# A change to a kernel

A Trainium2 kernel in raw Bass. Each change is traced through the code before it is run; then its result is given, and at the end why.

## The inputs

From the reference program:

~~~python
D_MODEL = 2048
BATCH = 1
SEQ = 256
DEPTH = 1
N_MEM = 256
D_MIX = 2 * D_MODEL
D_SSD = D_MIX // 2
D_SC = D_MIX - D_SSD
SSD_HEADDIM = 64
SSD_HEADS = D_SSD // SSD_HEADDIM
SSD_GROUPS = 4
SSD_STATE = 128
SSD_CONV = 4
SSD_CHUNK = 256
D_XBC = D_SSD + 2 * SSD_GROUPS * SSD_STATE
DT_MIN = 1e-3
DT_MAX = 1e-1
SC_CONV = 3
SC_GROUPS = 16
XA_HEADS = 4
XA_HEADDIM = 128
D_XA = XA_HEADS * XA_HEADDIM
D_FF = ((8 * D_MODEL + 3 * 256 - 1) // (3 * 256)) * 256
NORM_EPS = 1e-5
D_IN_PROJ = D_SSD + D_XBC + SSD_HEADS + 3 * D_SC
IN_SPLITS = [D_SSD,
             D_SSD + D_XBC,
             D_SSD + D_XBC + SSD_HEADS,
             D_SSD + D_XBC + SSD_HEADS + D_SC,
             D_SSD + D_XBC + SSD_HEADS + 2 * D_SC]
CHUNK = 64
Q_BLOCK = 128
HEAD_DIM = 64
N_HEADS_DIFF = D_MODEL // (4 * HEAD_DIM)
N_HEADS_SB = D_MODEL // (4 * HEAD_DIM)
N_HEADS_CH = D_MODEL // (4 * HEAD_DIM)
DIFF_WIDTH = N_HEADS_DIFF * 2 * HEAD_DIM
SB_WIDTH = N_HEADS_SB * HEAD_DIM
def setup_inputs(seed=0):
    out = dict(first_inputs(seed))
    for name, value in second_inputs(seed + 1).items():
        if name != "x":
            out[name + "_2"] = value
    return out
def setup_inputs(seed=0):
    import zlib
    import numpy as np
    out = dict(_drawn_inputs(seed))
    spreads = {}
    factors = {'d_skip': 6.176,
     'ssd_norm': 3.839,
     'sc_norm': 4.28,
     'mem_norm': 8.0,
     'norm_xa': 8.0,
     'norm_ffn': 4.111,
     'lambda_q2_2': 8.0,
     'lambda_k2_2': 7.822,
     'diff_subln_2': 2.747,
     'sb_norm_2': 2.841,
     'ch_norm_2': 2.889,
     'conv_b_2': 7.018,
     'lambda_q1_2': 64.0,
     'lambda_k1_2': 8.0,
     'ffn_norm_2': 3.43}
    for name, (base, spread) in spreads.items():
        noise = np.random.default_rng([zlib.crc32(name.encode()), seed]).standard_normal(out[name].shape)
        drawn = base * np.exp(spread * noise) if base else spread * noise
        out[name] = jnp.asarray(drawn.astype(out[name].dtype))
    for name, factor in factors.items():
        out[name] = (out[name] * factor).astype(out[name].dtype)
    return out
~~~

## The kernel

This version passes the check below. Parts that the changes do not touch are left out, as marked.

~~~python
from contextlib import ExitStack
import numpy as np
import concourse.bass as bass
from concourse import mybir
F32 = mybir.dt.float32
F32R = mybir.dt.float32r
ALU = mybir.AluOpType
ACT = mybir.ActivationFunctionType
AX = mybir.AxisListType.X
P = 128
T = 256
BLK = 128
SUB = 8 * BLK
UNIT = 2 * SUB
NRAW = 3
# ... lines 16 to 29 left out
    _o += _w
# ... lines 31 to 36 stand in the diff
        out[name] = (at, w)
        at += w
    return out, at
C1OFF, NC1 = offsets(C1)
# ... lines 41 to 53 stand in the diff
    def play(self, e):
        seen = {}
        for waits, fn, sem in self.todo:
            need = {}
            for s, v in waits:
# ... lines 59 to 66 left out
            if sem is not None:
                ins.then_inc(sem, 1)
class Pool:
    def __init__(self, bufs):
        self.free = [(b, ()) for b in bufs]
    def get(self):
        return self.free.pop(0)
    def put(self, buf, *toks):
        self.free.append((buf, toks))
# ... lines 76 to 79 left out
        self.free = ()
# ... lines 81 to 84 left out
def build(nc, d, out):
    ctx = ExitStack()
    with ctx:
        def sb(name, shape, dt=F32):
            return ctx.enter_context(nc.sbuf_tensor(name, shape, dt))
        def sem(name):
            return ctx.enter_context(nc.semaphore(name))
# ... lines 92 to 94 left out
        X = sb("X", [P, 16 * T])
        H = Operand(sb("H", [P, 2, 16 * T], F32R))
# ... lines 97 to 99 left out
        AR = sb("AR", [P, 17152])
        PS = ctx.enter_context(nc.psum_tensor("PS", [P, 8, 512], F32))
        pe, act, dve, pool, sp = (Engine(sem(n)) for n in ("s_pe", "s_act", "s_dve", "s_pool", "s_sp"))
        s_w = [sem(f"s_w{i}") for i in range(NRAW)]
        s_x = [sem(f"s_x{i}") for i in range(4)]
        s_c, s_v, s_m, s_c2, s_g, s_h, s_out = (sem(n) for n in ("s_c", "s_v", "s_m", "s_c2", "s_g", "s_h", "s_out"))
# ... lines 106 to 111 left out
        SM = AR[:, g1:g1 + 512]
# ... lines 113 to 120 left out
        ident, tri = cst("ident"), cst("tri")
# ... lines 122 to 129 stand in the diff
        hi_tok, lo_tok, done = {}, {}, {}
        state = {"load": 0, "split": 0, "blk": 0}
        def load():
# ... lines 133 to 137 left out
            waits = (lo_tok[2 * (u - NRAW) + 1],) if u >= NRAW else ()
            sp.dma(raw[:, u % NRAW, :], d[name][i], s_w[u % NRAW], *waits)
        def split():
# ... lines 141 to 151 left out
                            hi_tok[s], landed, *used)
# ... lines 153 to 166 stand in the diff
        def mm(out_, l, r, start, stop, *waits, sig=False):
            return pe(lambda e: e.matmul(out_, l, r, start=start, stop=stop), *waits, sig=sig)
        def block(width, outs, pairs, first, last, waits):
            b = state["blk"]
            s, o = b // 8, (b % 8) * BLK
            state["blk"] = b + width
            ws = (hi_tok[s], lo_tok[s]) + tuple(waits)
# ... lines 174 to 176 left out
            for n, (out_, (xh, xl)) in enumerate(zip(outs, pairs)):
                ops = [(wh, xh), (wh, xl), (wl, xh)] if width == 1 else [(xh, wh), (xl, wh), (xh, wl)]
                for i, (l, r) in enumerate(ops):
                    sig = i == 2 and n == len(outs) - 1 and (end or last)
                    tok = mm(out_, l, r, first and i == 0, last and i == 2, *(ws if n == i == 0 else ()), sig=sig)
# ... lines 182 to 187 stand in the diff
            bank, free = acc.get()
            for m in range(n):
                for k in range(K):
                    tok = block(1, [bank[:, m * T:(m + 1) * T]], [(op.hi(k0 + k), op.lo(k0 + k))], k == 0, k == K - 1,
                                op.tok[k0 + k] + (free if k == 0 else ()))
            return bank, tok
# ... lines 194 to 200 left out
        def halves(op, k, n, src, *waits):
            hi, lo = op.hi(k, n), op.lo(k, n)
            a = act(lambda e: e.activation(hi, src, ACT.Copy), *waits, *op.free)
            b = dve(lambda e: e.tensor_tensor(lo, src, hi.bitcast(F32), ALU.subtract), a, *waits, *op.free)
# ... lines 205 to 207 left out
        def root(dst, ms, scale, eps, *waits):
            a = act(lambda e: e.activation(dst, ms, ACT.Ln, bias=eps, scale=scale), *waits)
            return a, act(lambda e: e.activation(dst, dst, ACT.Exp, scale=-0.5), a)
        class Sum:
# ... lines 212 to 214 left out
            def add(self, src, *waits):
                if self.tok is None:
                    self.tok = act(lambda e: e.activation(self.buf, src, ACT.Square), *waits, *self.w)
                    return self.tok
                q, w = tmp.get()
                a = act(lambda e: e.activation(q, src, ACT.Square), *waits, *w)
                self.tok = pool(lambda e: e.tensor_tensor(self.buf, self.buf, q, ALU.add), a, self.tok)
                tmp.put(q, self.tok)
                return a
# ... lines 224 to 231 stand in the diff
                t = mm(bank[:, 0:T], ones, s.buf[:, T:2 * T], False, True, sig=True)
                if self.cols is not None:
                    for i in range(2):
                        mm(bank[:, T + i:T + i + 1], s.buf[:, i * P:(i + 1) * P], ones[:, 0:1], True, False)
                        t = mm(bank[:, T + i:T + i + 1], s.buf[:, T + i * P:T + (i + 1) * P], ones[:, 0:1], False, True,
                               sig=True)
                    root(self.cols, bank[:, T:T + 2], 1.0 / 2048, self.eps, t)
                a, self.ok = root(self.r, bank[:, 0:T], 1.0 / 2048, self.eps, t, *self.free)
                misc.put(bank, a)
                tmp.put(s.buf, t)
# ... lines 242 to 249 left out
        def times(dst, src, r, *waits):
            return dve(lambda e: e.tensor_tensor(two(dst), two(src), both(r), ALU.mult), *waits)
        def gained(op, k, src, gain, *waits):
            hi, lo, g = op.hi(k), op.lo(k), col(gain, k) if isinstance(gain, str) else gain[:, k:k + 1]
            a = act(lambda e: e.activation(hi, src, ACT.Copy, scale=g), *waits, *op.free)
            b = dve(lambda e: e.scalar_tensor_tensor(lo, src, g, hi.bitcast(F32), ALU.mult, ALU.subtract), a, *waits, *op.free)
# ... lines 256 to 260 left out
        for _ in range(NRAW):
            load()
        C_OK, V_OK = (s_c, 16), (s_v, 16)
        dve(None, V_OK, sig=False)
        act(None, V_OK, sig=False)
# ... lines 266 to 275 left out
        RN, RSQ, RN2 = AR[:, 16896:17152], SM[:, 224:480], SM[:, 224:480]
        sx = Sum()
        nx = Norm(sx, col("eps5"), RN)
        def first_squares():
            for k in range(0, 16, 2):
                sx.add(xt(k, 2), (s_x[k // 4], 16))
# ... lines 282 to 293 stand in the diff
            last = w[width - 1]()
            if bias is None:
                t = dve(lambda e: e.tensor_scalar(dst[:, 0:T], src[:, 0:T], last, None, ALU.mult), *waits)
            else:
                t = dve(lambda e: e.tensor_scalar(dst[:, 0:T], src[:, 0:T], last, bias, ALU.mult, ALU.add), *waits)
            for sh in range(1, width):
                wi = w[width - 1 - sh]()
                t = dve(lambda e, sh=sh, wi=wi: e.scalar_tensor_tensor(
                    dst[:, sh:T], src[:, 0:T - sh], wi, dst[:, sh:T], ALU.mult, ALU.add), t)
            return t
# ... lines 304 to 310 stand in the diff
            misc.put(bank, a1)
            for i in range(2):
                c = dve(lambda e, i=i: e.scalar_tensor_tensor(
                    v[:, i * T:(i + 1) * T], v[:, i * T:(i + 1) * T], col("sc_norm", 2 * j + i), q[:, i * T:(i + 1) * T],
                    ALU.mult, ALU.mult), rt, vt)
            tmp.put(q, c)
            tmp.put(v, halves(Y, 2 * j, 2, v, c))
# ... lines 318 to 328 stand in the diff
            for i in range(2):
                vt = conv(v[:, i * T:(i + 1) * T], u[:, i * T:(i + 1) * T],
                          lambda n, i=i, j=j: col("sc_conv_w", n * 16 + 2 * j + i), None, (c,) + w, 3)
            tmp.put(u, vt)
            vt = times(v, v, RN, vt)
# ... lines 334 to 340 stand in the diff
            t = times(u, bank, RN, t, *w)
            acc.put(bank, t)
# ... lines 343 to 347 left out
            a = act(lambda e: e.activation(dst if dst is not None else q, q, ACT.Silu), ct, *waits)
            if dst is not None:
                tmp.put(q, a)
            return q, a
        for i in range(4):
            _, bc_tok = xbc(16 + 2 * i, Z[:, i * 512:(i + 1) * 512], None)
# ... lines 354 to 359 stand in the diff
                t = mm(bank[:, 256:384], BM[:, g * T + 128:(g + 1) * T], CM_[:, g * T + 128:(g + 1) * T], True, True, sig=True)
# ... lines 361 to 367 stand in the diff
        arow = SM[:, 128:160]
        adt = SM[:, 160:224]
        ssd_ready = []
        def dt_task():
# ... lines 372 to 374 left out
            c = dve(lambda e: e.tensor_tensor(xv, bdt[0:32, 0:T], RN[0:32, :], ALU.mult), tdt, *w, *w2)
            acc.put(bdt, c)
            c = dve(lambda e: e.tensor_scalar(xv, xv, col("dt_bias")[0:32, :], None, ALU.add), c)
            a = act(lambda e: e.activation(ab, xv, ACT.Abs), c)
# ... lines 379 to 385 stand in the diff
            c = dve(lambda e: e.tensor_scalar(mk, u1, 0.0, None, ALU.is_equal), c, *wm)
            k1 = dve(lambda e: e.tensor_tensor(u1, u1, mk, ALU.add), c)
            k2 = dve(lambda e: e.tensor_tensor(ab, ab, mk, ALU.add), c)
            k3 = dve(lambda e: e.reciprocal(rc, u1), k1)
# ... lines 390 to 396 stand in the diff
                        k6, *f)
# ... lines 398 to 405 left out
                                                                 arow, ALU.mult, ALU.mult), c, ar)
# ... lines 407 to 413 stand in the diff
            t = mm(bank[:, 32:64], tri[:, 0:128], adt[:, 32:64], False, True, sig=True)
# ... lines 415 to 424 stand in the diff
                    tt = pe(lambda e, t=t, i=i: e.transpose(bank[:, t * T + i * P:t * T + (i + 1) * P],
                                                              q[:, i * T + t * P:i * T + (t + 1) * P], ident), a, *f)
            dst = XS.rearrange("p (t n) -> p t n", t=2)[:, :, j * T:(j + 1) * T]
            xs_tok[j] = act(lambda e: e.activation(dst, bank.rearrange("p (t n) -> p t n", t=2), ACT.Copy), tt)
            misc.put(bank, xs_tok[j])
# ... lines 430 to 447 stand in the diff
                bank, f = misc.get()
                w0 = [ADT[:, 2 * p, h:h + 1].to_broadcast([P, P]) for p in range(2)]
                w1 = [ADT[:, 2 * p + 1, h:h + 1].to_broadcast([P, P]) for p in range(2)]
                mm(bank[:, 0:384], w0[0], TRIr, True, False, *ssd_ready, *f)
# ... lines 452 to 464 left out
                c0 = dve(lambda e, h=h, E=E, cb=cb: e.scalar_tensor_tensor(
                    E[:, 0:256], cb[:, 0:256], dtT[:, h:h + 1], E[:, 0:256], ALU.mult, ALU.mult), a0, cb_tok[g])
                c1_ = dve(lambda e, h=h, E=E, cb=cb: e.scalar_tensor_tensor(
                    E[:, 256:384], cb[:, 256:384], dtT[:, 32 + h:33 + h], E[:, 256:384], ALU.mult, ALU.mult), a1)
                for o, cc in ((0, c0), (256, c1_)):
# ... lines 470 to 476 stand in the diff
                mm(o, XS[:, 64 * h:64 * h + 64], E[:, 0:256], True, False, c, xs_tok[h // 4], *f)
                t = mm(o[:, 128:256], XS[:, 2048 + 64 * h:2048 + 64 * h + 64], E[:, 256:384], False, True, sig=True)
                tmp.put(E, t)
# ... lines 480 to 487 stand in the diff
            for p in range(2):
# ... lines 489 to 495 stand in the diff
            r = qs[0][:, 0:T]
# ... lines 497 to 503 stand in the diff
                    c = dve(lambda e, k=k: e.scalar_tensor_tensor(
                        Z[:, k * T:(k + 1) * T], Z[:, k * T:(k + 1) * T], col("ssd_norm", k), r, ALU.mult, ALU.mult),
                        rt, z_tok[k])
# ... lines 507 to 517 stand in the diff
            if op is not None:
                for i in range(2):
                    gained(op, 2 * j + i, xt(2 * j + i), gain, c)
            if s is not None:
# ... lines 522 to 525 left out
        Y.free = (t,)
        drain()
# ... lines 528 to 532 left out
        def mem_squares():
            for k in range(0, 16, 2):
                sm.add(XS[:, k * T:(k + 2) * T], (s_m, 16))
                if k % 4:
                    yield
            yield from nm.task()
        def mem_operand():
            for k in range(16):
# ... lines 541 to 547 stand in the diff
            residual(bank, t, j, sx, Y, "norm_xa")
# ... lines 549 to 556 stand in the diff
            dst = QT[:, j * 512:(j + 1) * 512]
            q_tok = dve(lambda e, bank=bank, dst=dst: e.scalar_tensor_tensor(
                two(dst), two(bank), 128.0 ** -0.5, both(RN), ALU.mult, ALU.mult), t, need(nx), *z_end)
            acc.put(bank, q_tok)
        Y.free = (t,)
        drain()
# ... lines 563 to 569 left out
        def xa_head(h):
            st = stat[:, 8 * h:8 * h + 8]
            bank, f = misc.get()
            for t in range(2):
                tt = mm(bank[:, t * T:(t + 1) * T], QT[:, h * T + t * P:h * T + (t + 1) * P], KT[:, h * T:(h + 1) * T],
                        True, True, q_tok, k_tok, *f, sig=t == 1)
            c = dve(lambda e: e.tensor_reduce(st[:, 0:2], bank.rearrange("p (t n) -> p t n", t=2), AX, ALU.max, negate=True), tt)
            Pb, w = tmp.get()
            for t in range(2):
                a = act(lambda e, t=t: e.activation(Pb[:, t * T:(t + 1) * T], bank[:, t * T:(t + 1) * T], ACT.Exp,
                                                     bias=st[:, t:t + 1], accum_out=st[:, 2 + t:3 + t]), c, *w)
            misc.put(bank, a)
            c = dve(lambda e: e.reciprocal(st[:, 4:6], st[:, 2:4]), a)
# ... lines 583 to 589 stand in the diff
                    tt = pe(lambda e, m=m, t=t: e.transpose(bank[:, m * T + t * P:m * T + (t + 1) * P],
                                                              Pb[:, t * T + m * P:t * T + (m + 1) * P], ident), cn, *f)
            PT, w = tmp.get()
# ... lines 593 to 599 stand in the diff
            for m in range(2):
                tt = mm(bank[:, 0:T], VM[:, m * 512 + h * P:m * 512 + (h + 1) * P], PT[:, m * T:(m + 1) * T],
                        m == 0, m == 1, a, *v_tok, *f, sig=m == 1)
# ... lines 603 to 609 stand in the diff
                v_tok.append(act(lambda e, j=j, m=m, b=banks[m]: e.activation(
                    VM[:, m * 512 + j * T:m * 512 + (j + 1) * T], b[:, 0:T], ACT.Copy, scale=mcol[:, m:m + 1]), t, nm.ok))
                acc.put(banks[m], v_tok[-1])
        H.free = (t,)
# ... lines 614 to 619 stand in the diff
            residual(bank, t, j, sx, H, "norm_ffn")
        Y.free = (t,)
# ... lines 622 to 628 stand in the diff
                    q, w = tmp.get()
                    tg = times(q, bg, RN, tg, need(n), *w)
                    acc.put(bg, tg)
# ... lines 632 to 652 left out
        g12 = SM[:, 480:496]
        g12_tok = dve(lambda e: e.tensor_tensor(g12, vec[:, VOFF["norm_final"][0]:VOFF["norm_final"][0] + 16],
                                                vec[:, VOFF["attn_norm_2"][0]:VOFF["attn_norm_2"][0] + 16], ALU.mult))
        act(None, g12_tok, sig=False)
        dve(None, g12_tok, sig=False)
# ... lines 658 to 665 stand in the diff
        n1 = Norm(sx, col("eps5"), RN, SM[:, 496:498])
        s2 = Sum()
        n2 = Norm(s2, col("eps6"), RN2, SM[:, 498:500])
        rr = []
        def middle():
            yield from n1.task()
            for k in range(16):
                c = dve(lambda e, k=k: e.scalar_tensor_tensor(xt(k), xt(k), col("norm_final", k), RN, ALU.mult, ALU.mult),
                        n1.ok, *H.tok[k])
                if k % 2:
# ... lines 676 to 685 stand in the diff
        lam = SM[:, 0:16]
        lv = k2("lam")
        Dr, MCr = CR[:, 0:384], CR[:, 384:448]
        dr_tok = dve(lambda e: e.tensor_copy(Dr, k2("dist")))
        mc_tok = dve(lambda e: e.tensor_copy(MCr, k2("mc")))
# ... lines 691 to 702 left out
        c = dve(lambda e: e.reciprocal(lam[:, 7:8], lam[:, 6:7]), c)
        c0 = dve(lambda e: e.tensor_tensor(lam[:, 8:9], lam[:, 5:6], lam[:, 7:8], ALU.mult), c)
        c1_ = dve(lambda e: e.tensor_tensor(lam[:, 9:10], lam[:, 7:8], lam[:, 7:8], ALU.mult), c)
# ... lines 706 to 711 stand in the diff
        g8 = G_row[0:8, :]
        act.dma(g8[:, 127:319], d["rel"], s_g, *gw)
        c = dve(lambda e: e.tensor_copy(g8[:, 0:127], g8[:, 127:128].to_broadcast([8, 127])), (s_g, 16), *gw)
# ... lines 715 to 717 left out
        act.dma(scratch, g8, s_g, c)
        hank_src = bass.AP(tensor=scratch.tensor, offset=0, ap=[[1, P], [512, 8], [1, 256]])
        tmp.put(G_row, (s_g, 32))
        QA, KA, VA = AR[:, 0:2048], AR[:, 2048:4096], AR[:, 4096:6144]
# ... lines 722 to 737 stand in the diff
                    a = act(lambda e, j=j, m=m, b=banks[m]: e.activation(
# ... lines 739 to 750 stand in the diff
            misc.put(bank, a1)
            yield
# ... lines 753 to 755 left out
        def turn(Wb, wt):
# ... lines 757 to 759 left out
            WT, w = tmp.get()
            a = act(lambda e: e.activation(WT[:, 0:384], bank[:, 0:384], ACT.Copy), tt, *w)
            misc.put(bank, a)
# ... lines 763 to 776 stand in the diff
                    cm = dve(lambda e, o=o, n=n, i=i, bank=bank, c=c: e.tensor_reduce(
                        st[:, 2 * c + i:2 * c + i + 1], bank[:, o:o + n], AX, ALU.max, negate=True), tt)
                Pb, w = tmp.get()
                for o, n, i in ((0, 128, 0), (128, 256, 1)):
                    a = act(lambda e, o=o, n=n, i=i, bank=bank, c=c, Pb=Pb: e.activation(
                        Pb[:, o:o + n], bank[:, o:o + n], ACT.Exp, bias=st[:, 2 * c + i:2 * c + i + 1],
# ... lines 783 to 787 left out
            r0 = dve(lambda e: e.tensor_scalar(st[:, 8:10], st[:, 8:10], inv, None, ALU.mult), r, *lam_ok)
            r1 = dve(lambda e: e.tensor_scalar(st[:, 10:12], st[:, 10:12], nlam, None, ALU.mult), r)
            for o, n, i in ((0, 128, 0), (128, 256, 1)):
                m = dve(lambda e, o=o, n=n, i=i: e.tensor_scalar(Ps[1][:, o:o + n], Ps[1][:, o:o + n],
                                                                 st[:, 10 + i:11 + i], None, ALU.mult), r1)
# ... lines 793 to 803 stand in the diff
            yield from scaled(bank, tt, ones, 1.0 / 128, eps_a, gain_a, h, *lam_ok)
# ... lines 805 to 814 stand in the diff
            o_bank = None
# ... lines 816 to 822 stand in the diff
                q, w2 = tmp.get()
                z_, q_ = z[:, 0:384], q[:, 0:384]
                zc = dve(lambda e, bank=bank, z_=z_: e.tensor_tensor(z_, bank[:, 0:384], CMk, ALU.mult), tt, *w)
                misc.put(bank, zc)
                a = act(lambda e, z_=z_, q_=q_: e.activation(q_, z_, ACT.Abs), zc, *w2)
                a = act(lambda e, q_=q_: e.activation(q_, q_, ACT.Exp, scale=-1.0), a)
# ... lines 829 to 835 stand in the diff
                tt = mm(bank[:, 256:384], TRI2, q[:, 256:384], True, True, sig=True)
                tmp.put(q, tt)
                c = dve(lambda e, bank=bank, z_=z_: e.tensor_tensor(z_, bank[:, 0:384], z_, ALU.add), tt)
# ... lines 839 to 851 stand in the diff
        def band_pair(i):
# ... lines 853 to 863 stand in the diff
                tt = mm(bank[:, 320:384], Ir, MCr, False, True, sig=True)
                for o, n, k in ((0, 128, 0), (128, 256, 1)):
                    cm = dve(lambda e, o=o, n=n, k=k, bank=bank, st=st: e.tensor_reduce(
                        st[:, k:k + 1], bank[:, o:o + n], AX, ALU.max, negate=True), tt)
                Pb, w = tmp.get()
                for o, n, k in ((0, 128, 0), (128, 256, 1)):
                    a = act(lambda e, o=o, n=n, k=k, bank=bank, Pb=Pb, st=st: e.activation(
                        Pb[:, o:o + n], bank[:, o:o + n], ACT.Exp, bias=st[:, k:k + 1], accum_out=st[:, 2 + k:3 + k]), cm, *w)
                misc.put(bank, a)
                r = dve(lambda e, st=st: e.reciprocal(st[:, 4:6], st[:, 2:4]), a)
# ... lines 874 to 897 stand in the diff
        drain()
        sx = Sum()
        for j in range(8):
            bank, t = mtiles(Y, 8, 2, 8)
            residual(bank, t, j, sx, H, "ffn_norm_2")
        Y.free = (t,)
        sx = ffn(True, col("eps6"), None, None)
        outs = 0
        nx = Norm(sx, col("eps6"), RN)
        for _ in nx.task():
# ... lines 908 to 913 left out
        sp(None, (s_out, outs), (s_g, 32), (s_h, 16), sig=False)
        assert state["blk"] == 16 * len(order), (state, len(order))
        with nc.Block() as blk:
            @blk.sync
            def _(e):
                sp.play(e)
            @blk.scalar
            def _(e):
                act.play(e)
            @blk.vector
            def _(e):
                dve.play(e)
            @blk.gpsimd
            def _(e):
                pool.play(e)
            @blk.tensor
            def _(e):
# ... lines 931 to 951 left out
def layout(a):
    f = np.float32
    w = a["w_in"][0]
    z, xs, bc = w[:, 0:2048], w[:, 2048:4096], w[:, 4096:5120]
    dt = np.concatenate([w[:, 5120:5152], np.zeros((2048, 96), f)], axis=1)
    su, sb_, sc = w[:, 5152:7200], w[:, 7200:9248], w[:, 9248:11296]
# ... lines 958 to 1017 left out
~~~

## The check

Each version is built for the chip and then run in the instruction-level simulator with its race detector on. The run must end, and the outputs must be finite and agree with the reference within bounds. A version can fail by a data race, a semaphore race, a deadlock, NaN or inf, wrong values, a read of memory that it has not written, or a refusal by the build. The simulator fills memory that was never written with NaN and refuses most reads of bytes that still belong to an earlier tile.

## Change 1, to the kernel above

~~~diff
--- before.py
+++ after.py
@@ -31,6 +31,7 @@
 NVEC = _o
 C1 = [("ident", 128), ("tri", 384), ("mneg", 128)]
 C2 = [("bd", 128), ("tri2", 128), ("flip", 128), ("nm", 384), ("cm", 384), ("dist", 384), ("mc", 64), ("lam", 256)]
+C2_KEPT = 1152
 def offsets(table):
     out, at = {}, 0
     for name, w in table:
@@ -41,13 +42,33 @@
 C2OFF, NC2 = offsets(C2)
 UNITS = [("w_in", 89), ("w_out", 32), ("w_q", 4), ("w_k", 4), ("w_v", 4), ("w_o", 4), ("ffn", 132),
          ("w_qkv_2", 48), ("w_o_2", 16), ("ffn_2", 132)]
+class Bound:
+    def matmul(self, *a, **k):
+        return lambda e: e.matmul(*a, **k)
+    def transpose(self, *a, **k):
+        return lambda e: e.transpose(*a, **k)
+    def activation(self, *a, **k):
+        return lambda e: e.activation(*a, **k)
+    def tensor_tensor(self, *a, **k):
+        return lambda e: e.tensor_tensor(*a, **k)
+    def tensor_scalar(self, *a, **k):
+        return lambda e: e.tensor_scalar(*a, **k)
+    def scalar_tensor_tensor(self, *a, **k):
+        return lambda e: e.scalar_tensor_tensor(*a, **k)
+    def tensor_reduce(self, *a, **k):
+        return lambda e: e.tensor_reduce(*a, **k)
+    def tensor_copy(self, *a, **k):
+        return lambda e: e.tensor_copy(*a, **k)
+    def reciprocal(self, *a, **k):
+        return lambda e: e.reciprocal(*a, **k)
+BOUND = Bound()
 class Engine:
     def __init__(self, sem):
         self.sem, self.n, self.todo = sem, 0, []
     def __call__(self, fn, *waits, sig=True):
         if sig:
             self.n += 1
-        self.todo.append((waits, fn, self.sem if sig else None))
+        self.todo.append((waits, fn and fn(BOUND), self.sem if sig else None))
         return (self.sem, self.n)
     def dma(self, out, in_, sem, *waits):
         self.todo.append((waits, lambda e: e.dma_start(out, in_).then_inc(sem, 16), None))
@@ -122,8 +143,8 @@
         ones = tri[:, 128:256]
         TRIr, MNr, Ir = CR[:, 0:384], CR[:, 384:512], CR[:, 512:640]
         sI = [CR[:, 640 + 128 * i:768 + 128 * i] for i in range(2)]
-        acc = Pool([PS[:, i, :] for i in range(4)])
-        misc = Pool([PS[:, i, :] for i in range(4, 8)])
+        acc = Pool([PS[:, i, :] for i in range(3)])
+        misc = Pool([PS[:, i, :] for i in range(3, 8)])
         tmp = Pool(list(g_bufs))
         order = [(name, i) for name, n in UNITS for i in range(n)]
         n_sub = 2 * len(order)
@@ -153,14 +174,23 @@
             if s % 2:
                 load()
         active, queue = [], []
-        def step(width=2):
-            while queue and len(active) < width:
-                active.append(queue.pop(0))
-            for g in list(active):
+        room = [2]
+        def holding(n, task):
+            return n, task
+        def step(width=4):
+            while queue and len(active) < width and queue[0][0] <= room[0]:
+                n, g = queue.pop(0)
+                room[0] -= n
+                active.append((n, g))
+            for n, g in list(active):
                 try:
                     next(g)
                 except StopIteration:
-                    active.remove(g)
+                    active.remove((n, g))
+                    room[0] += n
+        def pause(n):
+            for _ in range(n):
+                yield
         def drain():
             while queue or active:
                 step()
@@ -182,6 +212,7 @@
             if end:
                 done[s] = tok
                 split()
+            if (b + width) % 4 == 0:
                 step()
             return tok
         def mtiles(op, K, n=2, k0=0):
@@ -224,8 +255,8 @@
         class Norm:
             def __init__(self, s, eps, r, cols=None, free=()):
                 self.s, self.eps, self.r, self.cols, self.free, self.ok = s, eps, r, cols, free, None
-            def task(self):
-                yield
+            def task(self, lag=4):
+                yield from pause(lag)
                 s = self.s
                 bank, f = misc.get()
                 mm(bank[:, 0:T], ones, s.buf[:, 0:T], True, False, s.tok, *f)
@@ -282,12 +313,13 @@
                 if k % 4:
                     yield
             pe(None, cr2, C_OK, sig=False)
-            yield from nx.task()
-        queue.append(first_squares())
+            yield from nx.task(6)
+        queue.append(holding(1, first_squares()))
         rsq = []
         mix = [AR[:, o:o + 512] for o in range(9728, G0, 512)]
         for b in mix:
             tmp.put(b)
+        room[0] += 4
         Z, XS, CB = AR[:, 0:4096], AR[:, 4096:8192], AR[:, 8192:9728]
         def conv(dst, src, taps, bias, waits, width):
             w = [lambda i=i: taps(i) for i in range(width)]
@@ -304,7 +336,7 @@
         def sc_norm(j, v, vt):
             q, w = tmp.get()
             a = act(lambda e: e.activation(q, v, ACT.Square), vt, *w)
-            yield
+            yield from pause(4)
             bank, f = misc.get()
             t = mm(bank, ones, q, True, True, a, *f, sig=True)
             a1, rt = root(q, bank, 1.0 / 128, col("eps5"), t)
@@ -318,11 +350,11 @@
         for j in range(8):
             bu, tu = mtiles(H, 16)
             u, w = tmp.get()
+            bc, tc = mtiles(H, 16)
             if j == 0:
                 rsq.append(dve(lambda e: e.tensor_tensor(RSQ, RN, RN, ALU.mult), need(nx)))
             a = times(u, bu, RSQ, tu, rsq[0], *w)
             acc.put(bu, a)
-            bc, tc = mtiles(H, 16)
             c = dve(lambda e, u=u, bc=bc: e.tensor_tensor(u, bc, u, ALU.mult), tc, a)
             acc.put(bc, c)
             v, w = tmp.get()
@@ -334,7 +366,7 @@
             bb, tb = mtiles(H, 16)
             vt = dve(lambda e, v=v, bb=bb: e.tensor_tensor(v, bb, v, ALU.mult), tb, vt)
             acc.put(bb, vt)
-            queue.append(sc_norm(j, v, vt))
+            queue.append(holding(1, sc_norm(j, v, vt)))
         def xbc(i0, dst, ready, *waits):
             bank, t = mtiles(H, 16)
             u, w = tmp.get()
@@ -354,6 +386,7 @@
         BM, CM_ = Z[:, 0:1024], Z[:, 1024:2048]
         cb_tok = [None] * 4
         def cb_task():
+            yield from pause(4)
             for g in range(4):
                 bank, f = misc.get()
                 mm(bank[:, 0:256], BM[:, g * T:g * T + 128], CM_[:, g * T:(g + 1) * T], True, True, bc_tok, *f)
@@ -361,7 +394,7 @@
                 cb_tok[g] = act(lambda e, g=g, bank=bank: e.activation(CB[:, g * 384:(g + 1) * 384], bank[:, 0:384], ACT.Copy), t)
                 misc.put(bank, cb_tok[g])
                 yield
-        queue.append(cb_task())
+        queue.append(holding(0, cb_task()))
         bdt, tdt = mtiles(H, 16, 1)
         dtT = SM[:, 0:64]
         nacs = SM[:, 64:128]
@@ -379,7 +412,7 @@
             a = act(lambda e: e.activation(e1, ab, ACT.Exp, scale=-1.0), a)
             c1_ = dve(lambda e: e.tensor_scalar(u1, e1, 1.0, None, ALU.add), a)
             a = act(lambda e: e.activation(ab, u1, ACT.Ln), c1_)
-            yield
+            yield from pause(2)
             c = dve(lambda e: e.tensor_scalar(u1, u1, -1.0, None, ALU.add), a)
             m, wm = tmp.get()
             mk, rc = m[0:32, 0:T], m[0:32, T:2 * T]
@@ -390,7 +423,7 @@
             k4 = dve(lambda e: e.tensor_tensor(ab, ab, e1, ALU.mult), k2)
             k5 = dve(lambda e: e.tensor_tensor(ab, ab, rc, ALU.mult), k3, k4)
             k6 = dve(lambda e: e.scalar_tensor_tensor(xv, xv, 0.0, ab, ALU.max, ALU.add), k5)
-            yield
+            yield from pause(4)
             bank, f = misc.get()
             for t in range(2):
                 tt = pe(lambda e, t=t: e.transpose(bank[:, t * 32:(t + 1) * 32], xv[:, t * P:(t + 1) * P], ident[0:32, 0:32]),
@@ -407,7 +440,7 @@
             h = dve(lambda e: e.tensor_copy(ADT[:, 0:2, :], adt), c2)
             l = dve(lambda e: e.tensor_tensor(ADT[:, 2:4, :], adt, ADT[:, 0:2, :].bitcast(F32).rearrange("p a b -> p (a b)"),
                                               ALU.subtract), h)
-            yield
+            yield from pause(3)
             bank, f = misc.get()
             mm(bank[:, 0:32], tri[:, 0:128], adt[:, 0:32], True, True, c2, *f)
             mm(bank[:, 32:64], ones, adt[:, 0:32], True, False)
@@ -415,10 +448,10 @@
             c = dve(lambda e: e.tensor_scalar(nacs, bank[:, 0:64], -1.0, None, ALU.mult), t)
             misc.put(bank, c)
             ssd_ready.extend([c, l])
-        queue.append(dt_task())
+        queue.append(holding(3, dt_task()))
         xs_tok = [None] * 8
         def xs_task(j, q, a):
-            yield
+            yield from pause(5)
             bank, f = misc.get()
             for t in range(2):
                 for i in range(2):
@@ -430,18 +463,13 @@
             tmp.put(q, tt)
         for j in range(8):
             q, a = xbc(2 * j, None, None)
-            queue.append(xs_task(j, q, a))
-        drain()
+            queue.append(holding(0, xs_task(j, q, a)))
+        while None in cb_tok:
+            step()
         z_tok = [None] * 16
-        for j in range(8):
-            bank, t = mtiles(H, 16)
-            zj = Z[:, j * 512:(j + 1) * 512]
-            c = times(zj, bank, RN, t, *cb_tok)
-            acc.put(bank, c)
-            a = act(lambda e, zj=zj: e.activation(zj, zj, ACT.Silu), c)
-            z_tok[2 * j] = z_tok[2 * j + 1] = a
-        H.free = (t,)
         def ssd_pair(i):
+            while len(ssd_ready) < 2 or xs_tok[i // 2] is None:
+                yield
             es = []
             for h in (2 * i, 2 * i + 1):
                 g = h // 8
@@ -470,7 +498,9 @@
                     c = dve(lambda e, h=h, E=E, o=o: e.scalar_tensor_tensor(
                         E[:, o:o + 128], ident, col("d_skip", h), E[:, o:o + 128], ALU.mult, ALU.add), cc)
                 es.append((h, E, c))
-            yield
+            yield from pause(6)
+            while z_tok[i] is None:
+                yield
             bank, f = misc.get()
             for h, E, c in es:
                 o = bank[64 * (h % 2):64 * (h % 2) + 64, 0:T]
@@ -480,8 +510,9 @@
             zt = Z[:, i * T:(i + 1) * T]
             z_tok[i] = dve(lambda e: e.tensor_tensor(zt, bank[:, 0:T], zt, ALU.mult), t, z_tok[i])
             misc.put(bank, z_tok[i])
+            pair_done[i] = True
         def ssd_group(g):
-            while any(z_tok[i] in z_silu for i in range(4 * g, 4 * g + 4)):
+            while not all(pair_done[4 * g:4 * g + 4]) or not z_all:
                 yield
             zs = [Z[:, (4 * g + 2 * p) * T:(4 * g + 2 * p + 2) * T] for p in range(2)]
             qs = []
@@ -489,7 +520,7 @@
                 q, w = tmp.get()
                 a = act(lambda e, p=p, q=q: e.activation(q, zs[p], ACT.Square), z_tok[4 * g + 2 * p], z_tok[4 * g + 2 * p + 1], *w)
                 qs.append(q)
-            yield
+            yield from pause(4)
             bank, f = misc.get()
             for n in range(4):
                 t = mm(bank[:, 0:T], ones, qs[n // 2][:, (n % 2) * T:(n % 2 + 1) * T], n == 0, n == 3, a, *f, sig=n == 3)
@@ -497,7 +528,7 @@
             a1, rt = root(r, bank[:, 0:T], 1.0 / 512, col("eps5"), t)
             misc.put(bank, a1)
             tmp.put(qs[1], t)
-            yield
+            yield from pause(2)
             for p in range(2):
                 for i in range(2):
                     k = 4 * g + 2 * p + i
@@ -507,11 +538,20 @@
                 last = halves(H, 4 * g + 2 * p, 2, zs[p], c)
             tmp.put(qs[0], c)
             z_end.append(last)
-        z_silu, z_end = set(z_tok), []
+        pair_done, z_all, z_end = [False] * 16, [], []
         for g in range(4):
             for i in range(4):
-                queue.append(ssd_pair(4 * g + i))
-            queue.append(ssd_group(g))
+                queue.append(holding(2, ssd_pair(4 * g + i)))
+            queue.append(holding(2, ssd_group(g)))
+        for j in range(8):
+            bank, t = mtiles(H, 16)
+            zj = Z[:, j * 512:(j + 1) * 512]
+            c = times(zj, bank, RN, t, *cb_tok)
+            acc.put(bank, c)
+            a = act(lambda e, zj=zj: e.activation(zj, zj, ACT.Silu), c)
+            z_tok[2 * j] = z_tok[2 * j + 1] = a
+        H.free = (t,)
+        z_all.append(t)
         def residual(bank, t, j, s=None, op=None, gain=None):
             c = dve(lambda e: e.tensor_tensor(xt(2 * j, 2), xt(2 * j, 2), bank, ALU.add), t)
             acc.put(bank, c)
@@ -541,7 +581,7 @@
                 gained(H, k, XS[:, k * T:(k + 1) * T], "mem_norm", (s_m, 16))
                 if k % 2:
                     yield
-        queue.append(mem_squares())
+        queue.append(holding(1, mem_squares()))
         sx = Sum()
         for j in range(8):
             bank, t = mtiles(H, 16)
@@ -549,8 +589,8 @@
         H.free = (t,)
         drain()
         nx = Norm(sx, col("eps5"), RN)
-        queue.append(nx.task())
-        queue.append(mem_operand())
+        queue.append(holding(0, nx.task()))
+        queue.append(holding(0, mem_operand()))
         KT, VM, QT = Z[:, 0:1024], Z[:, 1024:2048], Z[:, 2048:3072]
         for j in range(2):
             bank, t = mtiles(Y, 16)
@@ -583,7 +623,7 @@
             for t in range(2):
                 cn = dve(lambda e, t=t: e.tensor_scalar(Pb[:, t * T:(t + 1) * T], Pb[:, t * T:(t + 1) * T],
                                                         st[:, 4 + t:5 + t], None, ALU.mult), c)
-            yield
+            yield from pause(5)
             bank, f = misc.get()
             for m in range(2):
                 for t in range(2):
@@ -593,7 +633,7 @@
             a = act(lambda e: e.activation(PT, bank, ACT.Copy), tt, *w)
             misc.put(bank, a)
             tmp.put(Pb, tt)
-            yield
+            yield from pause(2)
             while len(v_tok) < 4:
                 yield
             bank, f = misc.get()
@@ -603,7 +643,7 @@
             tmp.put(PT, tt)
             misc.put(bank, halves(Y, h, 1, bank[:, 0:T], tt))
         for h in range(4):
-            queue.append(xa_head(h))
+            queue.append(holding(2, xa_head(h)))
         for j in range(2):
             banks, t = rows(H)
             for m in range(2):
@@ -614,6 +654,7 @@
         drain()
         c2_free = [t for b, toks in tmp.free if any(b is m for m in mix) for t in toks]
         tmp.free = [x for x in tmp.free if not any(x[0] is m for m in mix)]
+        room[0] -= 5
         sx = Sum()
         for j in range(8):
             bank, t = mtiles(Y, 4)
@@ -622,7 +663,7 @@
         def ffn(conv2, eps, op, gain):
             s = None
             n = Norm(sx, eps, RN)
-            queue.append(n.task())
+            queue.append(holding(0, n.task(5)))
             for a0, a1 in PARTS:
                 for j in range(a0, a1, 2):
                     bg, tg = mtiles(H, 16)
@@ -658,8 +699,6 @@
         sx = ffn(False, col("eps5"), H, g12)
         c2 = AR[:, 9216:9216 + NC2]
         act.dma(c2, d["c2"], s_c2, *c2_free)
-        for o in (9216 + NC2, 9216 + NC2 + 512):
-            tmp.put(AR[:, o:o + 512])
         def k2(name):
             o, w = C2OFF[name]
             return c2[:, o:o + w]
@@ -676,10 +715,10 @@
                     s2.add(xt(k - 1, 2), c)
                 if k % 4 == 3:
                     yield
-            yield from n2.task()
+            yield from n2.task(5)
             c = dve(lambda e: e.tensor_tensor(RN, RN, RN2, ALU.mult), n2.ok, c)
             rr.append(dve(lambda e: e.tensor_tensor(SM[:, 496:498], SM[:, 496:498], SM[:, 498:500], ALU.mult), c))
-        queue.append(middle())
+        queue.append(holding(1, middle()))
         C2_OK = (s_c2, 16)
         pe(None, C2_OK, sig=False)
         dve(None, C2_OK, sig=False)
@@ -706,6 +745,10 @@
         c1_ = dve(lambda e: e.tensor_scalar(lam[:, 9:10], lam[:, 9:10], 1e-5, None, ALU.mult), c1_)
         c2_ = dve(lambda e: e.tensor_scalar(lam[:, 10:11], col("diff_subln_2"), 1.0 - (0.8 - 0.6), None, ALU.mult))
         lam_ok = (c0, c1_, c2_)
+        for i in range(3):
+            o = 9216 + C2_KEPT + 512 * i
+            tmp.put(AR[:, o:o + 512], dr_tok, mc_tok, lam_ok[1])
+        room[0] += 5
         inv, nlam, eps_a, gain_a = lam[:, 7:8], lam[:, 8:9], lam[:, 9:10], lam[:, 10:11]
         base = 9216
         G_row, gw = tmp.get()
@@ -722,16 +765,23 @@
         QB, KB, VB = AR[:, 6144:7168], AR[:, 7168:8192], AR[:, 8192:9216]
         QC, KC, VC = AR[:, 0:1024], AR[:, 1024:2048], AR[:, 2048:3072]
         HK = AR[:, 3072:5120]
-        def qkv(dq, dk, dv, n, *waits):
-            toks = []
-            for dst, sc in ((dq, 0.125), (dk, 1.0)):
-                for j in range(n // 2):
-                    bank, t = mtiles(H, 16)
-                    while not rr:
-                        step()
+        def qk(dq, dk, n, *waits):
+            todo = [(dst, sc, j) for dst, sc in ((dq, 0.125), (dk, 1.0)) for j in range(n // 2)]
+            late = 0 if rr else 2
+            banks = []
+            for i, (dst, sc, j) in enumerate(todo):
+                banks.append(mtiles(H, 16))
+                if i < late:
+                    continue
+                while not rr:
+                    step()
+                for dst, sc, j in todo[0:i + 1] if i == late else [todo[i]]:
+                    bank, t = banks.pop(0)
                     b_ = dve(lambda e, j=j, bank=bank, dst=dst, sc=sc: e.scalar_tensor_tensor(
                         two(dst[:, j * 512:(j + 1) * 512]), two(bank), sc, both(RN), ALU.mult, ALU.mult), t, rr[0], *waits)
                     acc.put(bank, b_)
+            return b_, t
+        def values(dv, n, *waits):
             for j in range(n // 2):
                 banks, t = rows(H)
                 for m in range(2):
@@ -739,12 +789,12 @@
                         dv[:, m * n * P + j * T:m * n * P + (j + 1) * T], b[:, 0:T], ACT.Copy,
                         scale=SM[:, 496 + m:497 + m]), t, rr[0], *waits)
                     acc.put(banks[m], a)
-            return (b_, a), t
-        a_tok, t = qkv(QA, KA, VA, 8)
+            return a, t
+        a_tok, t = qk(QA, KA, 8)
         def scaled(o_bank, tt, mat, scale, eps, gain, tile, *waits):
             q, w = tmp.get()
             a = act(lambda e: e.activation(q[:, 0:T], o_bank[:, 0:T], ACT.Square), tt, *w, *waits)
-            yield
+            yield from pause(2)
             bank, f = misc.get()
             t = mm(bank[:, 0:T], mat, q[:, 0:T], True, True, a, *f, sig=True)
             a1, rt = root(q[:, T:2 * T], bank[:, 0:T], scale, eps, t)
@@ -763,14 +813,14 @@
             tmp.put(Wb, tt)
             return WT, a
         def diff_head(h):
-            st = SM[:, 32 + 16 * (h % 4):48 + 16 * (h % 4)]
+            st = SM[:, 16 + 16 * h:32 + 16 * h]
             si = dve(lambda e: e.tensor_scalar(sI[h % 2], ident, 2.0 ** -(h + 1), None, ALU.mult), *si_free[h % 2])
             Ps = []
             for c in range(2):
                 bank, f = misc.get()
                 lo_, hi_ = 64 * c, 64 * c + 64
                 mm(bank[:, 0:384], sI[h % 2], Dr, True, False, si, dr_tok, *f)
-                mm(bank[:, 0:128], QA[lo_:hi_, h * T:h * T + 128], KA[lo_:hi_, h * T:h * T + 128], False, False, *a_tok)
+                mm(bank[:, 0:128], QA[lo_:hi_, h * T:h * T + 128], KA[lo_:hi_, h * T:h * T + 128], False, False, a_tok)
                 tt = mm(bank[:, 128:384], QA[lo_:hi_, h * T + 128:(h + 1) * T], KA[lo_:hi_, h * T:(h + 1) * T],
                         False, True, sig=True)
                 for o, n, i in ((0, 128, 0), (128, 256, 1)):
@@ -793,11 +843,13 @@
                 wt = dve(lambda e, o=o, n=n, i=i: e.scalar_tensor_tensor(
                     Ps[0][:, o:o + n], Ps[0][:, o:o + n], st[:, 8 + i:9 + i], Ps[1][:, o:o + n], ALU.mult, ALU.add), m, r0)
             tmp.put(Ps[1], wt)
-            yield
+            yield from pause(7)
             WT, a = turn(Ps[0], wt)
-            yield
-            bank, f = misc.get()
-            mm(bank[:, 0:T], VA[:, h * P:(h + 1) * P], WT[:, 0:256], True, False, a, *a_tok, *f)
+            yield from pause(2)
+            while not av_tok:
+                yield
+            bank, f = misc.get()
+            mm(bank[:, 0:T], VA[:, h * P:(h + 1) * P], WT[:, 0:256], True, False, a, av_tok[0], *f)
             tt = mm(bank[:, 128:256], VA[:, 1024 + h * P:1024 + (h + 1) * P], WT[:, 256:384], False, True, sig=True)
             tmp.put(WT, tt)
             pv_tok.append(tt)
@@ -805,10 +857,13 @@
         si_free = [(cr2,), (cr2,)]
         pv_tok = []
         for h in range(8):
-            queue.append(diff_head(h))
-        b_tok, t = qkv(QB, KB, VB, 4)
+            queue.append(holding(2, diff_head(h)))
+        av_tok = []
+        av_tok.append(values(VA, 8)[0])
+        b_tok, t = qk(QB, KB, 4)
+        bv_tok, t = values(VB, 4)
         drain()
-        hk = [pv_tok[-1], pv_tok[-2], (s_g, 32)]
+        hk = [*pv_tok, (s_g, 32)]
         act.dma(HK.rearrange("p (h n) -> p h n", h=8), hank_src, s_h, *hk)
         NM, CMk, TRI2, BD, J = k2("nm"), k2("cm"), k2("tri2"), k2("bd"), k2("flip")
         def stick_pair(i):
@@ -816,7 +871,7 @@
             for h in (2 * i, 2 * i + 1):
                 lo_, hi_ = 64 * (h % 2), 64 * (h % 2) + 64
                 bank, f = misc.get()
-                mm(bank[:, 0:256], KB[lo_:hi_, i * T:i * T + 128], QB[lo_:hi_, i * T:(i + 1) * T], True, True, *b_tok, *f)
+                mm(bank[:, 0:256], KB[lo_:hi_, i * T:i * T + 128], QB[lo_:hi_, i * T:(i + 1) * T], True, True, b_tok, *f)
                 tt = mm(bank[:, 256:384], KB[lo_:hi_, i * T + 128:(i + 1) * T], QB[lo_:hi_, i * T + 128:(i + 1) * T],
                         True, True, sig=True)
                 z, w = tmp.get()
@@ -829,7 +884,7 @@
                 a = act(lambda e, q_=q_: e.activation(q_, q_, ACT.Ln, bias=1.0), a)
                 c = dve(lambda e, z_=z_, q_=q_: e.scalar_tensor_tensor(q_, z_, 0.0, q_, ALU.max, ALU.add), a)
                 c = dve(lambda e, q_=q_: e.tensor_tensor(q_, q_, NM, ALU.mult), c)
-                yield
+                yield from pause(4)
                 bank, f = misc.get()
                 mm(bank[:, 0:256], TRI2, q[:, 0:256], True, False, c, *f)
                 mm(bank[:, 128:256], ones, q[:, 256:384], False, True)
@@ -839,13 +894,13 @@
                 misc.put(bank, c)
                 a = act(lambda e, z_=z_: e.activation(z_, z_, ACT.Exp), c)
                 c = dve(lambda e, z_=z_: e.tensor_tensor(z_, z_, CMk, ALU.mult), a)
-                yield
+                yield from pause(3)
                 if o_bank is None:
                     o_bank, f = misc.get()
                 else:
                     f = ()
                 o = o_bank[lo_:hi_, 0:T]
-                mm(o, VB[:, h * 64:h * 64 + 64], z[:, 0:256], True, False, c, *f)
+                mm(o, VB[:, h * 64:h * 64 + 64], z[:, 0:256], True, False, c, bv_tok, *f)
                 tt = mm(o[:, 128:256], VB[:, 512 + h * 64:512 + h * 64 + 64], z[:, 256:384], False, True, sig=True)
                 tmp.put(z, tt)
             yield from scaled(o_bank, tt, BD, 1.0 / 64, col("eps6"), col("sb_norm_2", i), 8 + i)
@@ -853,11 +908,11 @@
             o_bank = None
             for h in (2 * i, 2 * i + 1):
                 lo_, hi_ = 64 * (h % 2), 64 * (h % 2) + 64
-                st = SM[:, 96 + 16 * (h % 4):112 + 16 * (h % 4)]
+                st = SM[:, 96 + 16 * h:112 + 16 * h]
                 bank, f = misc.get()
                 hk_ = HK[:, h * T:(h + 1) * T]
                 mm(bank[:, 0:128], J, hk_[:, 128:256], True, False, (s_h, 16), *f)
-                mm(bank[:, 0:128], QC[lo_:hi_, i * T:i * T + 128], KC[lo_:hi_, i * T:i * T + 128], False, False, *c_tok)
+                mm(bank[:, 0:128], QC[lo_:hi_, i * T:i * T + 128], KC[lo_:hi_, i * T:i * T + 128], False, False, c_tok)
                 mm(bank[:, 64:128], Ir, MCr, False, True, mc_tok)
                 mm(bank[:, 128:384], J, hk_, True, False)
                 mm(bank[:, 128:384], QC[lo_:hi_, i * T + 128:(i + 1) * T], KC[lo_:hi_, i * T:(i + 1) * T], False, False)
@@ -874,24 +929,25 @@
                 for o, n, k in ((0, 128, 0), (128, 256, 1)):
                     wt = dve(lambda e, o=o, n=n, k=k, Pb=Pb, st=st: e.tensor_scalar(
                         Pb[:, o:o + n], Pb[:, o:o + n], st[:, 4 + k:5 + k], None, ALU.mult), r)
-                yield
+                yield from pause(5)
                 WT, a = turn(Pb, wt)
-                yield
+                yield from pause(2)
                 if o_bank is None:
                     o_bank, f = misc.get()
                 else:
                     f = ()
                 o = o_bank[lo_:hi_, 0:T]
-                mm(o, VC[:, h * 64:h * 64 + 64], WT[:, 0:256], True, False, a, *f)
+                mm(o, VC[:, h * 64:h * 64 + 64], WT[:, 0:256], True, False, a, cv_tok, *f)
                 tt = mm(o[:, 128:256], VC[:, 512 + h * 64:512 + h * 64 + 64], WT[:, 256:384], False, True, sig=True)
                 tmp.put(WT, tt)
             yield from scaled(o_bank, tt, BD, 1.0 / 64, col("eps6"), col("ch_norm_2", i), 12 + i)
         for i in range(4):
-            queue.append(stick_pair(i))
-        c_tok, t = qkv(QC, KC, VC, 4, *pv_tok[-2:])
+            queue.append(holding(2, stick_pair(i)))
+        c_tok, t = qk(QC, KC, 4, *pv_tok)
+        cv_tok, t = values(VC, 4, *pv_tok)
         H.free = (t,)
         for i in range(4):
-            queue.append(band_pair(i))
+            queue.append(holding(2, band_pair(i)))
         for j in range(8):
             bank, t = mtiles(Y, 8)
             residual(bank, t, j)
~~~

### Trace

1. Hunks in order.
 - `C2_KEPT = 1152`; `Bound`, with `fn and fn(BOUND)` at trace time.
 - `acc` has 3 banks (0-2), `misc` 5 (3-7).
 - `step` takes up to 4 tasks, gated by `room`, and runs every 4 blocks.
 - Longer `pause` delays in the tasks.
 - bc matmuls move ahead of the first RSQ use.
 - The z projection moves after the SSD tasks are queued, with new guards `pair_done`, `z_all`, `xs_tok`, `ssd_ready`.
 - `room` gets +4, -5, +5.
 - Three tmp buffers over the tail of c2 replace two beyond it.
 - `qkv` splits into `qk` and `values`, with `av_tok`, `bv_tok`, `cv_tok`.
 - `st` slices become one per head; `hk` and the C projections wait on all of `pv_tok`.

2. Bound. Does early evaluation capture a wrong value? A lambda now sees variables at its own call, which is what the source order means; `e` only selects the method later. The printed lambdas use matmul, transpose, activation, tensor_tensor, tensor_scalar, scalar_tensor_tensor, tensor_reduce, tensor_copy and reciprocal, all defined. `None` stays `None`. Lambdas in left-out lines cannot be checked.

3. acc with three banks. In the short-conv loop `bu` and `bc` are held together (2); both are put before `bb`. `bdt` is held until `dt_task` starts, beside one xbc bank (2). `rows` takes 2. In `qk` with `rr` empty, late = 2: i=0 and i=1 append banks, i=2 takes the third, then `todo[0:3]` pops all three in order. i=3 then takes one and pops one. With `rr` set, late = 0 and i=0 processes `todo[0:1]`. For n=8, `todo` has 8 entries, for n=4 it has 4, and every bank is put. The peak is 3, which just fits.

4. misc with five banks. Banks held across a yield: `o_bank` in stick and band pairs, and the output bank through `scaled`. Room at that stage is 2+4-5+5 = 6 once `middle` returns its 1, so at most three holding(2) tasks run. Three held plus one transient is 4.

5. Scheduler. Can the queue head starve? Room is 6 for `dt_task` (3), cb and xs take 0, room is 1 while the first `ffn` norm (0) runs, and `middle` (1) first steps after the +5. Diff heads (2) follow the +5. In SSD, groups 0, 1 and 2 can each hold 2 while waiting for `z_all`; the z loop does not depend on them, and `z_all.append(t)` precedes the next drain. Group g sits behind its own pairs in the FIFO, so its condition can come true. Tokens always name work already emitted, so moving tasks later creates no wait on a later instruction.

6. tmp supply. The count of `g_bufs` is in left-out lines. The visible load in diff is at most two buffers per task times three, plus a transient. Mix adds buffers at 9728, 10240 and on during SSD. An overdraw cannot be derived from the printed lines.

7. z after SSD. Does z overwrite BM/CM_ (Z[0:2048]) while CB is being made? `while None in cb_tok: step()` runs first and `times(..., *cb_tok)` waits for the ACT copies, which wait for PE. Does a pair read `xs_tok` early? Pair i uses heads 2i and 2i+1, h//4 = i//2, exactly the guarded index; pair 15 guards 7. The gate multiply waits `z_tok[i]`, non-None by the loop after the pause, and it carries the Silu token. Can the group's halves overwrite H while z matmuls still read it? The group needs `z_all`, appended after `H.free = (t,)`, and `halves` waits `op.free`. That closes the largest reorder.

8. step inside mtiles. A task may emit PE work between accumulating matmuls of an acc bank. By the Trainium skill's PSUM page, `first_mm` clears bits only in its own 2 KiB bank; tasks use banks 3-7 and accumulation uses 0-2, so the partial sums survive. `tok` is saved before the step.

9. c2 tail. Offsets: bd 0, tri2 128, flip 256, nm 384, cm 768, dist 1152, mc 1536, lam 1600, end 1856. `C2_KEPT` is exactly where dist starts. The buffers cover 10368-10880, 10880-11392 and 11392-11904; the old pair reached 12096, so nothing passes the old end. Dist is read by `dr_tok`, mc by `mc_tok`, and lam ahead of `c` and `c1_`; all three tokens are on the put. Columns past 11072 belonged to mix buffers, whose tokens the c2 DMA waits for through `c2_free`; `dr_tok` follows `dve(None, C2_OK)`. Some lam reads are in left-out lines, but the chain reaches `lam_ok[1]` through `c`.

10. Statistics. Diff h=0 uses SM 16-32, h=7 uses 128-144; lam is 0-16. Band h=0 uses 96-112, h=7 uses 208-224, ending where RN2 starts. Band heads 0-2 overlap diff heads 5-7. Is that ordered? The band reduce waits `tt`, whose PE group waits `c_tok`; the C projections wait all of `pv_tok`, and each pv matmul follows that head's Exp, scaling and turn. Ordered. An older owner of 160-224, `adt`, was last read long before.

11. Split tokens. `a_tok` is the last DVE evacuation of Q and K, and DVE is strict FIFO on the TensorE page, so one token covers all. V evacuations are on ACT: diff loops `while not av_tok` and waits `av_tok[0]`; stick waits `bv_tok`, assigned before its queueing; band waits `cv_tok`, also assigned first. Weight order stays Q, K, V for each part.

12. HK (3072-5120) overlays KA and VA; its DMA waits all eight `pv_tok`. QC, KC and VC (0-3072) overlay QA and KA; their writers wait the same list. With three heads active, completion out of head order no longer matters.

13. sI has two buffers and three active heads. The scale and both matmuls that use it lie before the head's first visible yield, so heads do not interleave there; the update of `si_free` is in left-out lines.

14. Weighing. No fault follows from the printed lines. The riskiest new access is the ssd_group write of H while z is still being projected, closed by `or not z_all` together with `H.free = (t,)`. What remains is the unseen tmp count and the unseen lambdas. The forecast is a pass.

Verdict before the run: it passes the check (chance of passing: 83 in 100).

### Result

The version passed the check.

## Why change 1 passed

A near version failed with a data race:

~~~text
PsumBankConflict: PSUM bank conflict (core 0): DVE READ(PS) and the earlier PE WRITE(PS) both use PSUM bank 6, partitions 0-31, and nothing orders them: the earlier instruction is PE instruction #6607 and engine DVE is only synchronized with PE instructions through #6605.
Prior Instruction I-17214 :  PE Matmult out=[dt.float32@PS_set+3328:[[4096, 128], [1, 256]]] in=[dt.float32@AR_set+256:[[17152, 128], [1, 256]], dt.float32@AR_set+2432:[[17152, 128], [1, 128]]] start_tensor_calc=True stop_tensor_calc=True tile_size=(128, 128) tile_position=(0, 0)  update:S[s_pe]++1
[cut]
~~~

From that version to this one:

~~~diff
--- before.py
+++ after.py
@@ -43,4 +43,24 @@
 UNITS = [("w_in", 89), ("w_out", 32), ("w_q", 4), ("w_k", 4), ("w_v", 4), ("w_o", 4), ("ffn", 132),
          ("w_qkv_2", 48), ("w_o_2", 16), ("ffn_2", 132)]
+class Bound:
+    def matmul(self, *a, **k):
+        return lambda e: e.matmul(*a, **k)
+    def transpose(self, *a, **k):
+        return lambda e: e.transpose(*a, **k)
+    def activation(self, *a, **k):
+        return lambda e: e.activation(*a, **k)
+    def tensor_tensor(self, *a, **k):
+        return lambda e: e.tensor_tensor(*a, **k)
+    def tensor_scalar(self, *a, **k):
+        return lambda e: e.tensor_scalar(*a, **k)
+    def scalar_tensor_tensor(self, *a, **k):
+        return lambda e: e.scalar_tensor_tensor(*a, **k)
+    def tensor_reduce(self, *a, **k):
+        return lambda e: e.tensor_reduce(*a, **k)
+    def tensor_copy(self, *a, **k):
+        return lambda e: e.tensor_copy(*a, **k)
+    def reciprocal(self, *a, **k):
+        return lambda e: e.reciprocal(*a, **k)
+BOUND = Bound()
 class Engine:
     def __init__(self, sem):
@@ -49,5 +69,5 @@
         if sig:
             self.n += 1
-        self.todo.append((waits, fn, self.sem if sig else None))
+        self.todo.append((waits, fn and fn(BOUND), self.sem if sig else None))
         return (self.sem, self.n)
     def dma(self, out, in_, sem, *waits):
~~~

The easiest break is the bank named inside deferred lambdas. In `xa_head` the name `bank` is bound three times, and the `tensor_reduce`, Exp, transpose and PT copy lambdas read it without a default argument, while `mm` receives a slice already cut. `fn and fn(BOUND)` evaluates each operand when the call is traced, so reads and matmuls name the same bank.

The near version stores bare `fn`, evaluated in `play` after all rebinding. The message's matmul writes PS+3328, which is bank 6, columns 256-511, from AR+256 and AR+2432. That is head 1, t=1, of the score matmuls. The DVE read is likely head 0's `tensor_reduce`: it waits for its own score matmul, likely #6605, but addresses the bank that head 0 took last, where head 1's scores are being written.

The kernel before the change also binds late and passed. With four misc banks and two tasks in step, a head's third bank is likely its first again, so for the `tensor_reduce` and Exp lambdas the wrong name gave the right bank. Five banks and three active heads end that rotation.

The deciding rule, that a Python closure reads a variable when it is called, comes from the code. The bank conflict comes from the message, and the Trainium skill's page "PSUM — Partial Sum Buffer" agrees with it.

On a chip. No chip run of this version is shown, and a pass in the simulator leaves that open.

The trace in hindsight. The forecast was right. Step 2 decided it: "a lambda now sees variables at its own call" is true and is what keeps the kernel correct. It asked only whether early evaluation could go wrong; it did not ask what late evaluation would do once the misc rotation changed, and step 14 ranked the H overwrite as riskiest instead. The recounted peaks, room sums, c2 offsets and SM slices hold. Steps 6 and 13, and part of steps 2 and 9, rested on left-out lines; the pass settles for the simulator the tmp supply, the unseen lambdas and the `si_free` update.

To carry over. When a change alters the number of rotating banks or the interleaving of tasks in a kernel that records lambdas for later replay, list every captured name that is rebound afterwards and check when each lambda is evaluated.
